# A change to a kernel

A Trainium2 kernel in Tile for eight cores. Each change is traced through the code before it is run; then its result is given, and at the end why.

## The inputs

From the reference program:

~~~python
D_MODEL = 1024
BATCH = 1
SEQ = 512
DEPTH = 1
CHUNK = 64
MIX_WIDTH = D_MODEL
LRU_WIDTH = MIX_WIDTH // 2
ATT_WIDTH = MIX_WIDTH - LRU_WIDTH
LRU_BLOCKS = 8
LRU_BLOCK_W = LRU_WIDTH // LRU_BLOCKS
CONV_W = 4
LRU_C = 8.0
ATT_HEADS = 8
ATT_HEAD_DIM = ATT_WIDTH // ATT_HEADS
Q_BLOCK = 128
D_FF = -(-8 * D_MODEL // (3 * 256)) * 256
IN_COLS = 2 * LRU_WIDTH + 3 * ATT_WIDTH
EPS = 1e-6
CONV_WIDTH = D_MODEL // 2
CONV_GROUPS = 8
CONV_K = 3
ATTN_HEADS = 8
HEAD_DIM = 64
ATTN_WIDTH = ATTN_HEADS * HEAD_DIM
N_BRANCH = 2
FFN_HIDDEN = 2816
FFN_CONV_K = 3
IN_SPLITS = (CONV_WIDTH, CONV_WIDTH, CONV_WIDTH, ATTN_WIDTH, ATTN_WIDTH, ATTN_WIDTH, ATTN_HEADS, N_BRANCH * D_MODEL)
IN_WIDTH = sum(IN_SPLITS)
_drawn_inputs = setup_float32
def setup_float32(seed=0):
    out = dict(first_inputs(seed))
    for name, value in second_inputs(seed + 1).items():
        if name != "x":
            out[name + "_2"] = value
    return out
def setup_float32(seed=0):
    import zlib
    import numpy as np
    out = dict(_drawn_inputs(seed))
    spreads = {}
    factors = {'b_rg': 8.0,
     'b_ig': 8.0,
     'norm_mix_g_2': 2.859,
     'b_gate_2': 8.0,
     'norm_ffn_g_2': 12.461,
     'norm_f_g_2': 7.704}
    for name, (base, spread) in spreads.items():
        noise = np.random.default_rng([zlib.crc32(name.encode()), seed]).standard_normal(out[name].shape)
        drawn = base * np.exp(spread * noise) if base else spread * noise
        out[name] = __import__('jax').numpy.asarray(drawn.astype(out[name].dtype))
    for name, factor in factors.items():
        out[name] = (out[name] * factor).astype(out[name].dtype)
    return out
def setup_inputs():
    return {k: jnp.asarray(v).astype(jnp.bfloat16) for k, v in setup_float32(0).items()}
~~~

## The kernel

This version passes the check below. Parts that the changes do not touch are left out, as marked.

~~~python
import concourse.bass as bass
from concourse import mybir
AF = mybir.ActivationFunctionType
OP = mybir.AluOpType
AX = mybir.AxisListType
BF = mybir.dt.bfloat16
F32 = mybir.dt.float32
GROUPS = [list(range(8))]
EPS = 1e-6
def input_shard_spec():
    return {"x": (None, ("core_a", "core_b", "hbm"), None)}
def kernel(tc, ins, outs):
    nc = tc.nc
    with tc.sbuf_pool(name="sb", bufs=1) as sb, tc.sbuf_pool(name="wk", bufs=2) as wk, \
            tc.psum_pool(name="pp", bufs=7) as pp, tc.psum_pool(name="pw", bufs=1) as pw:
        Kernel(tc, nc, ins, outs[0], sb, wk, pp, pw).run()
class Kernel:
    def __init__(self, tc, nc, ins, out, sb, wk, pp, pw):
        self.tc, self.nc, self.ins, self.out = tc, nc, ins, out
        self.sb, self.wk, self.pp, self.pw = sb, wk, pp, pw
        self.nwarm = 0
        self.flight = []
    def ps(self, name):
        return self.pp.tile([128, 512], F32, name=name, tag="ps")
    def warm(self, n, rhs=None):
        rhs = self.pt[:] if rhs is None else rhs
        cols = 1
        for d in rhs.shape[1:]:
            cols *= d
        p = self.pw.tile([128, 512], F32, name=f"warm{self.nwarm}", tag="warm")
        self.nwarm += 1
        for _ in range(n):
            self.nc.tensor.matmul(p[:, 0:cols], self.ident[:], rhs, start=True, stop=True)
    def pump(self, mm, n):
        for _ in range(n):
            c = self.stream.pop(0)
            c(mm)
    def t(self, shape, dt, name, **kw):
        return self.sb.tile(shape, dt, name=name, **kw)
    def w(self, shape, dt, name, tag):
        return self.wk.tile(shape, dt, name=name, tag=tag)
    def consts(self):
        nc = self.nc
        g = nc.gpsimd
        self.ident = self.t([128, 128], BF, "ident")
        g.memset(self.ident[:], 0.0)
        g.affine_select(out=self.ident[:], in_=self.ident[:], pattern=[[-1, 128]], compare_op=OP.not_equal,
                        fill=1.0, base=0, channel_multiplier=1)
        self.ones = self.t([128, 128], BF, "ones")
        g.memset(self.ones[:], 1.0 / 1024)
        self.epst = self.t([128, 1], F32, "epst")
        g.memset(self.epst[:], EPS)
        self.onesb = self.t([128, 128], BF, "onesb")
        g.memset(self.onesb[:], 0.0)
        g.memset(self.onesb[0:64, 0:64], 1.0 / 512)
        g.memset(self.onesb[64:128, 64:128], 1.0 / 512)
        self.nones = self.t([128, 128], BF, "nones")
        g.memset(self.nones[:], -1.0)
        self.ntri = self.t([128, 128], BF, "ntri")
        g.affine_select(out=self.ntri[:], in_=self.nones[:], pattern=[[-1, 128]], compare_op=OP.is_ge,
                        fill=0.0, base=0, channel_multiplier=1)
        self.pt = self.t([128, 512], BF, "pt")
        g.memset(self.pt[:], 1.0)
        self.pones = self.pt[:, 128:256]
        g.affine_select(out=self.pt[:, 0:128], in_=self.pt[:, 0:128], pattern=[[1, 128]], compare_op=OP.is_ge,
                        fill=0.0, base=0, channel_multiplier=-1)
        self.cmask = self.t([128, 128], BF, "cmask")
        g.memset(self.cmask[:], 0.0)
        g.affine_select(out=self.cmask[:], in_=self.cmask[:], pattern=[[-1, 128]], compare_op=OP.is_ge,
                        fill=-1e30, base=0, channel_multiplier=1)
        self.kmask = self.t([128, 128], BF, "kmask")
        g.memset(self.kmask[:], 0.0)
        g.affine_select(out=self.kmask[:], in_=self.kmask[:], pattern=[[1, 128]], compare_op=OP.is_gt,
                        fill=-1e30, base=0, channel_multiplier=-1)
        self.tiny = self.t([128, 1], F32, "tiny")
        g.memset(self.tiny[:], 1e-36)
        self.sel = self.t([33, 128], BF, "sel")
        g.memset(self.sel[:], 0.0)
        g.memset(self.sel[0:1, :], 1.0)
        g.memset(self.sel[32:33, :], 1.0)
        self.tsc = self.t([128, 2], F32, "tsc")
        g.memset(self.tsc[64:128, 0:1], 0.7978845608028654)
        g.memset(self.tsc[64:128, 1:2], 0.0)
    def loads(self):
        nc, ins = self.nc, self.ins
        S = nc.sync
        self.pid = pid = nc.sync.partition_id()
        self.xin = self.t([64, 1024], BF, "xin")
        nc.scalar.dma_start(out=self.xin[:], in_=ins["x"][0])
        self.voff = {}
        self.va = self.t([8, 128], BF, "va")
        nc.scalar.dma_start(out=self.va[:], in_=ins["norm_mix"][0].rearrange("(k p) -> k p", p=128))
        self.wi = self.t([128, 8, 5, 64], BF, "wi")
        self.wsrc = ins["w_in"][0].rearrange("(k p) (b n) -> p k b n", p=128, b=5)
        vl = self.vl = self.t([8, 64], BF, "vl")
        for i, b in enumerate((0, 1, 2, 3)):
            S.dma_start(out=self.wi[:, :, i, :], in_=self.wsrc[:, :, b, bass.ds(pid * 64, 64)])
        for a, e, src in ((7, 8, ins["lru_lambda"][:, bass.ds(pid * 64, 64)]),
                          (0, 4, ins["conv_w"][0][:, bass.ds(pid * 64, 64)]), (4, 5, ins["conv_b"][:, bass.ds(pid * 64, 64)]),
                          (5, 6, ins["b_rg"][0][bass.ds(pid, 1), :]), (6, 7, ins["b_ig"][0][bass.ds(pid, 1), :])):
            S.dma_start(out=vl[a:e, :], in_=src)
    def vec_loads(self):
        ins, G = self.ins, self.nc.gpsimd
        pid = G.partition_id()
        self.wg = self.t([64, 2, 64], BF, "wg")
        for i, nm in enumerate(("w_rg", "w_ig")):
            G.dma_start(out=self.wg[:, i, :], in_=ins[nm][0][bass.ds(pid, 1)].rearrange("a c d -> c (a d)"))
        self.vr1, self.vr2 = self.t([16, 128], BF, "vr1"), self.t([37, 128], BF, "vr2")
        G.memset(self.vr2[:], 0.0)
        self.cf = self.t([6, 352], BF, "cf")
        self.bf_bc = self.t([128, 1], BF, "bf_bc")
        G.dma_start(out=self.vr1[0:8, 0:64], in_=ins["norm_lru_out"][0].rearrange("(k p) -> k p", p=64))
        G.dma_start(out=self.vr1[0:8, 64:128], in_=ins["norm_att_out"][0].rearrange("(k p) -> k p", p=64))
        G.dma_start(out=self.vr1[8:16, :], in_=ins["norm_ffn"][0].rearrange("(k p) -> k p", p=128))
        self.voff = {"gy": (1, 0), "norm_ffn": (1, 8), "b_gate": (2, 32), "cmw": (2, 34)}
        for i, (nm, ap) in enumerate((("norm_final", ins["norm_final"]), ("norm_mix_g_2", ins["norm_mix_g_2"][0]),
                                      ("norm_ffn_g_2", ins["norm_ffn_g_2"][0]), ("norm_f_g_2", ins["norm_f_g_2"]))):
            self.voff[nm] = (2, 8 * i)
            G.dma_start(out=self.vr2[8 * i:8 * i + 8, :], in_=ap.rearrange("(k p) -> k p", p=128))
        G.dma_start(out=self.cf[:],
                    in_=ins["conv_ffn_w_2"][0].rearrange("k (b n) -> (k b) n", b=2)[:, bass.ds(pid * 352, 352)])
        G.dma_start(out=self.bf_bc[:], in_=ins["b_f_2"][:, bass.ds(pid, 1)].to_broadcast([128, 1]))
        G.dma_start(out=self.vr2[32:34, :], in_=ins["b_gate_2"][0].rearrange("(b c) -> b c", c=128)[bass.ds(pid * 2, 2), :])
        G.dma_start(out=self.vr2[34:37, 0:64], in_=ins["conv_mix_w_2"][0][:, bass.ds(pid * 64, 64)])
    def dma(self, out, in_, after, window):
        d = self.nc.sync.dma_start(out=out, in_=in_)
        for dep in [after] + self.flight[-window:1 - window]:
            self.tc.add_manual_dep(d.ins, dep.ins.name,
                                   mybir.DependencyInfo(mybir.DependencyClass.Sync, mybir.DependencyReason.DATA),
                                   reason="pace")
        self.flight.append(d)
        return d
    def build_stream(self):
        ins, pid = self.ins, self.pid
        st = self.stream = []
        add = lambda o, i, w=3: st.append(lambda mm: self.dma(o(), i, mm, w))
        W = {}
        self.W = W
        def tile(name, shape, tag=None):
            def get():
                if name not in W:
                    W[name] = self.t(shape, BF, name, tag=tag or name)
                return W[name]
            return get
        def pair(name, w0, w1, tag=None, win=3):
            g = tile(name, [128, 8, 1024], tag)
            for s in range(0, 8, 2):
                for h, w in enumerate((w0, w1)):
                    add(lambda g=g, h=h, s=s: g()[h * 64:h * 64 + 64, s:s + 2, :],
                        w.rearrange("(s p) d -> p s d", p=64)[:, s:s + 2, :], win)
        def ffn_in(name, w):
            g = tile(name, [128, 8, 736], "wfi")
            src = w.rearrange("(k p) (b n) -> p k b n", p=128, b=2)
            for k in range(0, 8, 2):
                for b in range(2):
                    add(lambda g=g, k=k, b=b: g()[:, k:k + 2, 384 * b:384 * b + 352],
                        src[:, k:k + 2, b, bass.ds(pid * 352, 352)], 4)
        def ffn_out(name, w, wins, order):
            src = w.rearrange("(r c) d -> r c d", r=8)
            for j in order:
                nq = 8 if j < 2 else 6
                g = tile(f"{name}{j}", [128, nq, 1024], f"wfo{j}")
                cuts = (0, 4, 8) if j == order[-1] and name == "wd" else (0, nq)
                for a, e in zip(cuts, cuts[1:]):
                    for r in range(8):
                        add(lambda g=g, r=r, a=a, e=e: g()[r * 16:r * 16 + 16, a:e, :],
                            src[r, j * 128 + a * 16:j * 128 + e * 16, :].rearrange("(q p) d -> p q d", p=16),
                            wins[j] if len(cuts) == 2 else wins[j] + 2)
        add(lambda: self.wi[:, :, 4, :], self.wsrc[:, :, 4, bass.ds(pid * 64, 64)], 4)
        pair("wo", ins["w_out"][0][0:512], ins["w_out"][0][512:1024], win=4)
        ffn_in("wfi", ins["w_ffn_in"][0])
        ffn_out("wfo", ins["w_ffn_out"][0], (4, 4, 4), (0, 2, 1))
        w = ins["w_in_2"][0].rearrange("(k p) n -> p k n", p=128)
        g = tile("w2", [128, 8, 5, 64])
        gv = tile("wvf", [128, 8, 65])
        for i, b in enumerate((0, 3, 1, 4)):
            add(lambda g=g, i=i: g()[:, :, i, :], w[:, :, bass.ds(pid * 64 + b * 512, 64)])
        add(lambda: gv()[:, :, 0:64], w[:, :, bass.ds(pid * 64 + 5 * 512, 64)])
        add(lambda: gv()[:, :, 64:65], w[:, :, bass.ds(pid + 3072, 1)])
        add(lambda g=g: g()[:, :, 4, :], w[:, :, bass.ds(pid * 64 + 2 * 512, 64)])
        g = tile("w2g", [128, 8, 256])
        add(lambda g=g: g()[:, 0:4], w[:, 0:4, bass.ds(pid * 256 + 3080, 256)])
        add(lambda g=g: g()[:, 4:8], w[:, 4:8, bass.ds(pid * 256 + 3080, 256)])
        pair("wca", ins["w_out_conv_2"][0], ins["w_out_attn_2"][0], win=4)
        g = tile("wo2", [128, 8, 1024], "wo")
        src = ins["w_o_2"][0].rearrange("(s p) d -> p s d", p=128)
        for q in range(8):
            add(lambda g=g, q=q: g()[:, q:q + 1, :], src[:, q:q + 1, :], 4)
        ffn_in("wup", ins["w_up_2"][0])
        ffn_out("wd", ins["w_down_2"][0], (4, 3, 4), (0, 2, 1))
    def vec_a(self):
        nc = self.nc
        p = self.ps("vpa")
        nc.tensor.matmul(p[:, 0:8], self.va[:], self.ident[0:8, 0:8], start=True, stop=True)
        self.vta = self.t([128, 8], F32, "vta")
        nc.vector.tensor_copy(self.vta[:], p[:, 0:8])
    def vec_l(self, p):
        nc = self.nc
        for h in range(2):
            nc.tensor.matmul(p[64 * h:64 * h + 64, 0:8], self.vl[:], self.ident[0:8, 0:8], start=True, stop=True)
        self.vtl = self.t([128, 8], F32, "vtl")
        nc.vector.tensor_copy(self.vtl[:], p[:, 0:8])
    def vec_b1(self):
        nc = self.nc
        p = self.ps("vps1")
        nc.tensor.matmul(p[:, 0:16], self.vr1[:], self.ident[0:16, 0:16], start=True, stop=True)
        self.vt1 = self.t([128, 16], F32, "vt1")
        nc.vector.tensor_copy(self.vt1[:], p[:, 0:16])
    def vec_b2(self):
        nc = self.nc
        p = self.ps("vps2")
        nc.tensor.matmul(p[:, 0:37], self.vr2[:], self.ident[0:37, 0:37], start=True, stop=False)
        for j in (2, 0, 1):
            n = 128 if j < 2 else 96
            nc.tensor.matmul(p[0:n, 40 + 6 * j:46 + 6 * j], self.cf[:, j * 128:j * 128 + n], self.ident[0:6, 0:6],
                             start=False, stop=(j == 1))
        self.vt2 = self.t([128, 58], F32, "vt2")
        nc.vector.tensor_copy(self.vt2[:, 0:37], p[:, 0:37])
        nc.vector.tensor_copy(self.vt2[:, 40:52], p[:, 40:52])
        nc.vector.tensor_copy(self.vt2[0:96, 52:58], p[0:96, 52:58])
    def vec_b3(self):
        nc, G = self.nc, self.nc.gpsimd
        g1 = self.v("norm_final", 8)
        self.g12 = self.t([128, 8], F32, "g12")
        G.tensor_tensor(self.g12[:], g1, self.v("norm_mix_g_2", 8), op=OP.mult)
        gs = self.t([128, 8], F32, "gs")
        G.tensor_tensor(gs[:], g1, g1, op=OP.mult)
        self.onesg = self.t([128, 8, 128], BF, "onesg")
        G.tensor_tensor(self.onesg[:], self.ones[:].unsqueeze(1).to_broadcast([128, 8, 128]),
                        gs[:].unsqueeze(2).to_broadcast([128, 8, 128]), op=OP.mult)
        self.dgf = {}
        for b, j in ((1, 1), (0, 2), (1, 2)):
            n = 128 if j < 2 else 96
            d = self.dgf[b, j] = self.t([n, 3, n], BF, f"dgf{b}{j}")
            for i in range(3):
                c = 40 + 6 * j + 2 * i + b
# ... lines 237 to 239 left out
    def v(self, name, n=1, k=0, rows=128):
        i, o = self.voff[name]
        return (self.vt1 if i == 1 else self.vt2)[0:rows, o + k:o + k + n]
    def acts(self, name):
        self.nc.scalar.preload_act_table_set(name)
    def bc_k(self, ap):
        return ap.unsqueeze(2).to_broadcast([128, 8, 64])
    def bc_t(self, ap):
        return ap.unsqueeze(1).to_broadcast([128, 8, 64])
    def small(self, name):
        return self.w([128, 64], F32, name, "small")
    def rsqrt(self, p, out, name):
        nc = self.nc
        n = p.shape[0]
        l = self.small(name + "l")[0:n, 0:p.shape[1]]
        nc.scalar.activation(l, p, AF.Ln, bias=self.epst[0:n, 0:1])
        nc.scalar.activation(out, l, AF.Exp, scale=-0.5)
    def norm(self, x3, g, ones, name):
        nc = self.nc
# ... lines 259 to 270 left out
        for i in range(4):
            h = self.w([128, 2, 64], BF, f"{name}h{i}", f"h{i}")
            nc.vector.tensor_tensor(h[:], xg[:, 2 * i:2 * i + 2, :], r[:].unsqueeze(1).to_broadcast([128, 2, 64]),
                                    op=OP.mult)
            hs.append(h)
        return hs
    def residual(self, xo, xn, po, g, name, scale=None):
        nc = self.nc
        hs, sq = [], []
        for i in range(2):
            h4 = slice(4 * i, 4 * i + 4)
            if scale is None:
                nc.vector.tensor_tensor(xn[:, h4], xo[:, h4], po[i], op=OP.add)
            else:
                nc.vector.scalar_tensor_tensor(xn[:, h4], po[i], scale, xo[:, h4], op0=OP.mult, op1=OP.add)
            for q in (2 * i, 2 * i + 1):
                h = self.w([128, 2, 64], BF, f"{name}h{q}", f"h{q}")
                nc.vector.tensor_tensor(h[:], xn[:, 2 * q:2 * q + 2],
                                        g[:, 2 * q:2 * q + 2].unsqueeze(2).to_broadcast([128, 2, 64]), op=OP.mult)
                hs.append(h)
            s = self.w([128, 4, 64], BF, f"{name}sq{i}", f"sq{i}")
# ... lines 292 to 294 left out
    def mean(self, p, lhs, sq):
        for k in range(8):
            mm = self.nc.tensor.matmul(p, lhs(k), sq[k // 4][:, k % 4, :], start=(k == 0), stop=(k == 7))
        return mm
    def mean_t(self, p, sq, stop=True):
        for k in range(8):
            self.nc.tensor.matmul(p, sq[k // 4][:, k % 4, :], self.ones[:, 0:1], start=(k == 0), stop=(k == 7))
    def gather(self, hs, name, buf, r=None):
# ... lines 303 to 307 left out
        if r is not None:
            V = self.nc.vector
# ... lines 310 to 314 left out
            def bring():
                R = self.t([128, 8, 64], F32, f"{name}R", tag="R")
                p = self.pw.tile([128, 512], F32, name=f"{name}pR", tag="warm")
                self.nc.tensor.matmul(p[:], self.sel[:], Rr[:].rearrange("p s t -> p (s t)"), start=True, stop=True)
                self.nc.scalar.copy(R[:].rearrange("p s t -> p (s t)"), p[:])
                return R, Rr
        self.sends(pairs, repeat="R p f -> S p R f")
        return (lambda k: hall[k // kq][:, :, (k % kq) * 64:(k % kq) * 64 + 64]), bring
    def sends(self, pairs, **kw):
        outs = [o for o, _ in pairs]
        with self.tc.collective(replica_groups=GROUPS, shared_outs=outs, sems=len(pairs)) as cc:
            incs = [cc.remote_dma_broadcast_einops(o, i, remote_sem=cc.sems[n], **kw) for n, (o, i) in enumerate(pairs)]
            for n, (o, _) in enumerate(pairs):
                cc.wait_inc(cc.sems[n], incs[n], acquire=[o])
    def a2a(self, y, name, tag, n=128):
        r = self.t([128, 8, 64], BF, name, tag=tag)
        self.sends([(r[0:n, :, :], y[0:n, :].rearrange("p (s f) -> p s f", s=8))], rearrange="R p S f -> S p R f")
        return r
    def proj(self, p, hk, lhs, ks, M=128):
        for k in ks:
            mm = self.nc.tensor.matmul(p[0:M, :], lhs(k), hk(k), start=(k == 0), stop=(k == 7))
        return mm
    def tok_proj(self, pv3, hk, w, ks):
        for k in ks:
            for tt in range(4):
                for h in range(2):
                    mm = self.nc.tensor.matmul(pv3[h * 64:h * 64 + 64, tt, :], hk(k)[:, 2 * tt + h, :], w(k),
                                               start=(tt == 0 and k == 0), stop=(tt == 3 and k == 7))
        return mm
    def out_proj(self, w, ks, name):
        p = [self.ps(f"{name}{i}")[:, 0:256].rearrange("p (m t) -> p m t", m=4) for i in range(2)]
        n = len(ks)
        for h in range(2):
            for i, mv in enumerate(ks):
                for m in range(4):
                    mm = self.nc.tensor.matmul(p[h][:, m, :], w(i, 4 * h + m), mv, start=(i == 0 and m == 0),
                                               stop=(i == n - 1 and m == 3))
        return p, mm
    def run(self):
        nc = self.nc
        E = mybir.EngineType
        self.consts()
        with self.tc.manual_schedule(engines={E.PE, E.Activation, E.SP, E.DVE, E.Pool}):
            self.body()
    def body(self):
# ... lines 360 to 362 left out
        W = self.W
# ... lines 364 to 366 left out
        V, A = nc.vector, nc.scalar
# ... lines 368 to 372 left out
        V.tensor_scalar(s2[:, 1:2], s2[:, 1:2], 1.0 / 1024, EPS, op0=OP.mult, op1=OP.add)
        A.activation(s2[:, 2:3], s2[:, 0:1], AF.Ln, scale=1.0 / 1024, bias=s2[:, 1:2])
        A.activation(s2[:, 3:4], s2[:, 2:3], AF.Exp, scale=-0.5)
        i64 = self.ident[0:64, 0:64]
        dr = self.t([64, 2, 64], BF, "dr")
# ... lines 378 to 381 left out
        for hf in range(2):
# ... lines 383 to 387 left out
            for q in range(2):
                h = self.w([128, 2, 64], BF, f"n0h{2 * hf + q}", f"h{2 * hf + q}")
                k0 = 4 * hf + 2 * q
                V.tensor_tensor(h[:], p3[:, 2 * q:2 * q + 2],
                                self.vta[:, k0:k0 + 2].unsqueeze(2).to_broadcast([128, 2, 64]), op=OP.mult)
                hs.append(h)
        hk, _ = self.gather(hs, "hall0", 0)
# ... lines 395 to 409 left out
                               [ys[i // 2][:, i % 2, :] for i in range(8)], "po1")
        x1 = self.t([128, 8, 64], F32, "x1")
        hs, sq = self.residual(xT, x1, po, self.v("norm_ffn", 8), "n1")
        p = self.ps("n1ms")
        self.warm(2)
        self.mean(p[:, 0:64], lambda k: self.ones[:], sq)
        r = self.small("n1r")
        self.rsqrt(p[:, 0:64], r[:], "n1")
        self.acts("silu_and_others")
        hk, bring = self.gather(hs, "hall1", 1, r)
        po = self.ffn(hk, bring, "wfi", "wfo", "f1", None)
        x2 = self.t([128, 8, 64], F32, "x2", tag="x2")
        hs, sq = self.residual(x1, x2, po, self.g12, "n2")
        hk, bring, x3 = self.double_norm(x2, hs, sq)
        x4 = self.t([128, 8, 64], F32, "x4", tag="a")
        po = self.mix2(hk, bring)
        hs, sq = self.residual(x3, x4, po, self.v("norm_ffn_g_2", 8), "n4", 0.5)
        p = self.ps("n4ms")
        self.warm(2)
        self.mean(p[:, 0:64], lambda k: self.ones[:], sq)
        r = self.small("n4r")
        self.rsqrt(p[:, 0:64], r[:], "n4")
        self.acts("silu_and_others")
        hk, bring = self.gather(hs, "hall3", 1, r)
        self.warm(2, self.wide(hs))
        po = self.ffn(hk, bring, "wup", "wd", "f2", "cfw")
        assert not self.stream, len(self.stream)
        x5 = self.t([128, 8, 64], F32, "x5", tag="tri")
        hs, sq = self.residual(x4, x5, po, self.v("norm_f_g_2", 8), "n5")
        self.finish(hs, sq)
    def wide(self, hs):
        return hs[0][:].unsqueeze(1).to_broadcast([128, 4, 2, 64])
    def double_norm(self, x2, hs, sq):
        nc = self.nc
        A, V, G = nc.scalar, nc.vector, nc.gpsimd
        p1, p2 = self.ps("n2ms"), self.ps("n3ms")
        self.warm(2)
        self.mean(p1[:, 0:64], lambda k: self.ones[:], sq)
        self.mean(p2[:, 0:64], lambda k: self.onesg[:, k, :], sq)
        rr = self.t([128, 64], F32, "rr")
        r1 = self.t([128, 64], F32, "r1")
        V.tensor_scalar(rr[:], p1[:, 0:64], EPS, EPS * EPS, op0=OP.mult, op1=OP.add)
        V.tensor_tensor(rr[:], rr[:], p2[:, 0:64], op=OP.add)
        A.activation(rr[:], rr[:], AF.Ln)
        A.activation(rr[:], rr[:], AF.Exp, scale=-0.5)
        A.activation(r1[:], p1[:, 0:64], AF.Ln, bias=self.epst[:, 0:1])
        A.activation(r1[:], r1[:], AF.Exp, scale=-0.5)
        hk, bring = self.gather(hs, "hall2", 0, rr)
        x3 = self.t([128, 8, 64], F32, "x3", tag="xT")
        G.tensor_tensor(x3[:], x2[:], self.bc_k(self.v("norm_final", 8)), op=OP.mult)
        G.tensor_tensor(x3[:], x3[:], self.bc_t(r1[:]), op=OP.mult)
        return hk, bring, x3
    def finish(self, hs, sq):
        nc = self.nc
        ob = self.t([64, 4, 8, 256], BF, "oall", tag="wo")
        osb = [self.t([64, 256], BF, f"osb{i}", tag=("ra0", "ra1", "ra2", "gr0")[i]) for i in range(4)]
        pf = [self.ps(f"pf{i}") for i in range(4)]
        pm = self.ps("n5ms")
        def flip(i):
            for k in range(2):
                nc.tensor.matmul(pf[i][0:64, k * 128:(k + 1) * 128], hs[i][:, k, :], self.ident[:], start=(k == 0),
                                 stop=(k == 1))
        flip(0), flip(1)
        self.mean_t(pm[0:64, 0:1], sq)
        flip(2), flip(3)
        r = self.t([64, 1], F32, "r5")
        self.rsqrt(pm[0:64, 0:1], r[:], "n5")
        for i in range(4):
            if i % 2:
                nc.scalar.activation(osb[i][:], pf[i][0:64, 0:256], AF.Copy, scale=r[:, 0:1])
            else:
                nc.vector.tensor_scalar(osb[i][:], pf[i][0:64, 0:256], r[:, 0:1], None, op0=OP.mult)
        self.sends([(ob[:, i], osb[i][:]) for i in range(4)], repeat="R p f -> S p R f")
        for i in range(4):
            nc.sync.dma_start(out=self.out[0].rearrange("(r p) f -> p r f", p=64)[:, :, i * 256:(i + 1) * 256], in_=ob[:, i])
    def mix1(self, hk):
        nc, ins, wi = self.nc, self.ins, self.wi
        V, A = nc.vector, nc.scalar
        LO, HI = range(4), range(4, 8)
        pX, pl, pQ, pK, pG, pxc, pv = (self.ps(n) for n in ("pX", "vpl", "pQ", "pK", "pG", "pxc", "pv"))
        pv3 = pv[:, 0:256].rearrange("p (t d) -> p t d", t=4)
        lV = lambda k: wi[:, k, 4, :]
        def part(ps, b, ks):
            for k in ks:
                for o, p in enumerate(ps):
                    mm = nc.tensor.matmul(p[64 * o:64 * o + 64, :], wi[:, k, b + o, :], hk(k), start=(k == 0),
                                          stop=(k == 7))
            return mm
        for q in range(4):
            ks = range(2 * q, 2 * q + 2)
            mm = part((pX, pG), 0, ks)
            if q == 0:
                self.pump(mm, 21)
                part((pQ, pK), 2, ks)
                self.vec_l(pl)
                self.lru_params()
                self.acts("exp_and_others")
                dg = self.t([128, 2, 2, 64], BF, "dg")
                for i in range(2):
                    for o in range(2):
                        w = slice(64 * o, 64 * o + 64)
                        V.tensor_scalar(dg[w, i], self.ident[w, w].unsqueeze(1).to_broadcast([64, 2, 64]),
                                        self.vtl[w, i + 2 * o:i + 2 * o + 1], None, op0=OP.mult)
                hb = self.t([128, 1], F32, "hb")
                V.tensor_scalar(hb[0:64, :], self.vtl[0:64, 5:6], 0.5, None, op0=OP.mult)
                V.tensor_scalar(hb[64:128, :], self.vtl[64:128, 6:7], 0.5, None, op0=OP.mult)
            elif q != 2:
                part((pQ, pK), 2, range(2 * q - 2 * (q == 3), 2 * q + 2))
        xp = self.t([128, 515], BF, "xp")
        V.memset(xp[0:64, 0:3], 0.0)
        V.memset(xp[64:128, 0:1], 0.0)
        qT, kT = self.t([128, 512], BF, "qT"), self.t([128, 512], BF, "kT")
        A.copy(xp[0:64, 3:515], pX[0:64, :])
        V.tensor_copy(xp[64:128, 1:513], xp[0:64, 3:515])
        V.tensor_scalar(qT[64:128, :], pQ[0:64, :], 0.125, None, op0=OP.mult)
        A.copy(kT[64:128, :], pK[64:128, :])
        F = lambda nm: self.t([64, 512], F32, nm)
        ti, a, a2, hl = (F(n) for n in ("ti", "a", "a2", "hl"))
        tri, thg, g2 = (self.t([128, 512], F32, n) for n in ("tri", "thg", "g2"))
        tr = tri[0:64, :]
        lg = pG[64:128, :]
        P = nc.gpsimd
        gi = g2[64:128, :]
        for i in range(2):
            mm = nc.tensor.matmul(pxc[:], dg[:, i].rearrange("p a c -> p (a c)"), xp[:, i:i + 512], start=(i == 0),
                                  stop=(i == 1))
        Z = {n: self.ps(n) for n in ("z1", "z2", "z0")}
        where = {0: ("z0", 0), 1: ("z1", 0), 2: ("z2", 0), 3: ("z1", 384)}
        zv = {j: Z[n][:, o:o + 512 - 128 * j] for j, (n, o) in where.items()}
        for j, st in ((1, True), (3, False), (2, True), (0, True)):
            nc.tensor.matmul(zv[j], kT[64:128, j * 128:(j + 1) * 128], qT[64:128, j * 128:512], start=st, stop=False)
        for j, sp_ in ((1, False), (3, True), (2, True), (0, True)):
            nc.tensor.matmul(zv[j][:, 0:128], self.ident[:], self.kmask[:], start=False, stop=sp_)
        A.activation(gi, lg, AF.Square)
        P.tensor_scalar(gi, gi, 0.044715, 1.0, op0=OP.mult, op1=OP.add)
        na = self.t([128, 1280], F32, "na")
        sp = self.t([128, 1280], BF, "sp")
        part = {"z1": (0, 512), "z2": (512, 256), "z0": (768, 512)}
        def clip(n):
            o, w = part[n]
            V.tensor_scalar(na[:, o:o + w], Z[n][:, 0:w], 30.0, None, op0=OP.min)
        xc = self.t([128, 512], BF, "xc")
        V.tensor_scalar(xc[:], pxc[:], self.vtl[:, 4:5], None, op0=OP.add)
        clip("z1"), clip("z2"), clip("z0")
        pri = self.ps("pri")
        mm = nc.tensor.matmul(pri[:], self.wg[:].rearrange("p a d -> p (a d)"), xc[0:64, :], start=True, stop=True)
        self.tok_proj(pv3, hk, lV, range(8))
        self.warm(8)
        vS = self.t([128, 4, 64], BF, "vS")
        sv = self.sv
        ns = sv[:, 2:3]
        A.activation(tri[:], pri[:], AF.Tanh, scale=0.5, bias=hb[:, 0:1])
        A.activation(na[:, 0:768], na[:, 0:768], AF.Exp)
        A.activation(a[:], tr, AF.Exp, scale=ns, bias=ns)
        V.scalar_tensor_tensor(ti[:], tri[64:128, :], 1.0, xc[64:128, :], op0=OP.add, op1=OP.mult)
        V.tensor_tensor(tri[64:128, :], gi, lg, op=OP.mult)
        A.activation(na[:, 768:1280], na[:, 768:1280], AF.Exp)
        A.activation(thg[:], tri[:], AF.Tanh, scale=self.tsc[:, 0:1], bias=self.tsc[:, 1:2])
        th, tg = thg[0:64, :], thg[64:128, :]
        self.acts("natural_log_exp_and_others")
        A.activation(na[:, 0:768], na[:, 0:768], AF.Ln, bias=1.0)
        A.activation(na[:, 768:1280], na[:, 768:1280], AF.Ln, bias=1.0)
        V.tensor_tensor(a2[:], a[:], a[:], op=OP.mult)
        V.scalar_tensor_tensor(a2[:], a2[:], 1.0, th, op0=OP.add, op1=OP.mult)
        V.tensor_copy(vS[:], pv3)
        V.scalar_tensor_tensor(gi, tg, 1.0, lg, op0=OP.add, op1=OP.mult)
        for n in ("z1", "z2", "z0"):
            o, w = part[n]
            V.tensor_tensor(sp[:, o:o + w], Z[n][:, 0:w], na[:, o:o + w], op=OP.max)
        A.activation(a2[:], a2[:], AF.Ln, bias=self.tiny[0:64, 0:1])
        A.activation(a2[:], a2[:], AF.Exp, scale=0.5)
        spv = {1: sp[:, 0:384], 3: sp[:, 384:512], 2: sp[:, 512:768], 0: sp[:, 768:1280]}
        at = self.t([128, 1280], BF, "at")
        atv = {1: at[:, 0:384], 3: at[:, 384:512], 2: at[:, 512:768], 0: at[:, 768:1280]}
        Sb = {n: self.ps("s" + n) for n in ("z1", "z2", "z0")}
        zv = {j: Sb[n][:, o:o + 512 - 128 * j] for j, (n, o) in where.items()}
        for j, st in ((1, True), (3, False), (2, True), (0, True)):
            nc.tensor.matmul(zv[j], kT[64:128, j * 128:(j + 1) * 128], qT[64:128, j * 128:512], start=st, stop=False)
        def suffix(j, stop):
            n = 512 - 128 * j
            nc.tensor.matmul(zv[j][:, 0:128], self.ident[:], self.kmask[:], start=False, stop=False)
            for jj in range(3, j, -1):
                nc.tensor.matmul(zv[j][:, n - (512 - 128 * jj):n], self.nones[:], spv[jj], start=False, stop=False)
            nc.tensor.matmul(zv[j], self.ntri[:], spv[j], start=False, stop=stop)
        self.warm(4)
        suffix(3, False)
        suffix(2, True)
        suffix(1, True)
        A.activation(at[:, 512:768], Sb["z2"][:, 0:256], AF.Exp)
        A.activation(at[:, 0:512], Sb["z1"][:], AF.Exp)
        suffix(0, True)
        A.activation(at[:, 768:1280], Sb["z0"][:], AF.Exp)
        V.scalar_tensor_tensor(ti[:], ti[:], 0.5, a2[:], op0=OP.mult, op1=OP.mult)
        V.tensor_tensor_scan(hl[:], a[:], ti[:], 0.0, op0=OP.mult, op1=OP.add)
        y = self.t([128, 512], BF, "y1")
        V.scalar_tensor_tensor(y[0:64, :], gi, 0.5, hl[:], op0=OP.mult, op1=OP.mult)
        pya = self.ps("pya")
        for j in (3, 2, 1, 0):
            nc.tensor.matmul(pya[64:128, j * 128:(j + 1) * 128], vS[:, j, :], atv[j][:, 0:128], start=(j == 3), stop=False)
            if j < 3:
                nc.tensor.matmul(pya[64:128, (j + 1) * 128:512], vS[:, j, :], atv[j][:, 128:], start=False, stop=(j == 0))
        self.pump(A.copy(y[64:128, :], pya[64:128, :]), 6)
        return y
    def lru_params(self):
        nc = self.nc
        sv = self.sv = self.t([64, 4], F32, "sv")
        lam = self.vtl[0:64, 7:8]
        nc.vector.tensor_scalar(sv[:, 1:2], lam, -1.0, 30.0, op0=OP.mult, op1=OP.min)
        nc.scalar.activation(sv[:, 0:1], sv[:, 1:2], AF.Exp)
        nc.scalar.activation(sv[:, 0:1], sv[:, 0:1], AF.Ln, bias=1.0)
        nc.vector.scalar_tensor_tensor(sv[:, 1:2], lam, -1.0, sv[:, 0:1], op0=OP.mult, op1=OP.max)
        nc.vector.tensor_scalar(sv[:, 2:3], sv[:, 1:2], -4.0, None, op0=OP.mult)
        nc.vector.tensor_scalar(self.tsc[0:64, 0:1], sv[:, 1:2], 4.0, None, op0=OP.mult)
        nc.vector.tensor_scalar(self.tsc[0:64, 1:2], sv[:, 1:2], 4.0, None, op0=OP.mult)
    def ffn(self, hk, bring, wname, oname, name, conv):
        nc = self.nc
        wi = self.W[wname]
        A, V = nc.scalar, nc.vector
        W = [128, 128, 96]
        G, U = {}, {}
        acts = {}
        def lhs(b, j):
            return lambda k: wi[:, k, 384 * b + j * 128:384 * b + j * 128 + 128]
        def scaled(p, n, name, tag):
            u = self.w([128, 512], F32, name, tag)
            V.tensor_tensor(u[0:n, :].rearrange("p (s t) -> p s t", s=8), p[0:n, :].rearrange("p (s t) -> p s t", s=8),
                            r3[0:n], op=OP.mult)
            return u
        def act_silu(g, n):
            A.activation(g[0:n, :], g[0:n, :], AF.Silu)
        def last_tap(b, j, u):
            n = W[j]
            t = self.w([128, 512], F32, f"{name}t{b}{j}", f"cv{b}")
            A.activation(t[0:n, :], u[0:n, :], AF.Copy, scale=self.vt2[0:n, 44 + 6 * j + b:45 + 6 * j + b])
            return u, t
        def mid_tap(b, j, ut):
            m = self.w([128, 512], F32, f"{name}m{b}{j}", f"cv{b}")
            A.activation(m[:], ut[0][:], AF.Copy, scale=self.vt2[:, 42 + 6 * j + b:43 + 6 * j + b])
            return m
        def conv_b(b, j, ut, i):
            n, (u, t) = W[j], ut
            c = 40 + 6 * j + 2 * i + b
            V.scalar_tensor_tensor(t[0:n, 2 - i:512], u[0:n, 0:510 + i], self.vt2[0:n, c:c + 1], t[0:n, 2 - i:512],
                                   op0=OP.mult, op1=OP.add)
        def product(j, g, u, eng=None):
            n = W[j]
            acts[j] = self.w([128, 512], BF, f"{name}a{j}", f"act{j % 2}")
            (eng or V).tensor_tensor(acts[j][0:n, :], g[0:n, :], u[0:n, :], op=OP.mult)
        nc.gpsimd.tensor_copy(wi[:, :, 352:384], wi[:, :, 704:736])
        for j in range(2):
            G[j], U[j] = self.ps(f"{name}g{j}"), self.ps(f"{name}u{j}")
        pa, pb = self.ps(f"{name}a"), self.ps(f"{name}b")
        s8 = lambda ap: ap.rearrange("p (s t) -> p s t", s=8)
        def rest():
            self.proj(pa, hk, lhs(0, 2), range(8))
            for k in range(8):
                for h in range(2):
                    mm = nc.tensor.matmul(pb[64 * h:64 * h + 64, 0:256], wi[:, k, 640:704], hk(k)[:, 4 * h:4 * h + 4, :],
                                          start=(k == 0), stop=(k == 7))
        def rest_g(o3):
            V.tensor_tensor(o3[0:96], s8(pa[0:96, :]), r3[0:96], op=OP.mult)
        def rest_u(o3):
            V.tensor_tensor(o3[64:96], s8(pa[96:128, :]), r3[96:128], op=OP.mult)
            for h in range(2):
                o = slice(64 * h, 64 * h + 64)
                V.tensor_tensor(o3[0:64, 4 * h:4 * h + 4], pb[o, 0:256].rearrange("p (s t) -> p s t", s=4),
                                r3[o, 4 * h:4 * h + 4], op=OP.mult)
        def up_proj(b, j):
            return self.proj((G, U)[b][j], hk, lhs(b, j), range(8))
        for q in range(4):
            ks = range(2 * q, 2 * q + 2)
            if q == 3:
                r3 = bring()[0][:]
            self.proj(G[0], hk, lhs(0, 0), ks)
            if q == 0 and not conv:
                self.vec_b3()
            mm = self.proj(U[0], hk, lhs(1, 0), ks)
            if q == 0:
                self.pump(mm, 28 if conv else 21)
        if conv:
            ub = {}
            for i, (b, j) in enumerate(((1, 1), (0, 2), (1, 2))):
                u = ub[b, j] = self.t([W[j], 514], BF, f"ub{b}{j}", tag=("xp", "prod", "sp")[i])
                nc.gpsimd.memset(u[:, 0:2], 0.0)
            def conv_pe(b, j):
                n, p = W[j], self.ps(f"{name}c{b}{j}")
                for i in range(3):
                    nc.tensor.matmul(p[0:n, :], self.dgf[b, j][:, i, :], ub[b, j][:, i:i + 512], start=(i == 0),
                                     stop=(i == 2))
                return p
            g0, u0 = (scaled(p[0], W[0], f"{name}p{i}0", f"pr{i}") for i, p in enumerate((G, U)))
            g0, u0 = last_tap(0, 0, g0), last_tap(1, 0, u0)
            rest()
            t1 = [mid_tap(b, 0, u) for b, u in enumerate((g0, u0))]
            conv_b(0, 0, g0, 0), conv_b(1, 0, u0, 0)
            for (_, t), m in zip((g0, u0), t1):
                nc.gpsimd.tensor_tensor(t[:, 1:512], t[:, 1:512], m[:, 0:511], op=OP.add)
            act_silu(g0[1], 128)
            rest_g(s8(ub[0, 2][:, 2:514]))
            up_proj(0, 1)
            rest_u(s8(ub[1, 2][:, 2:514]))
            product(0, g0[1], u0[1])
            g1 = last_tap(0, 1, scaled(G[1], W[1], f"{name}p01", "pr0"))
            g2 = conv_pe(0, 2)
            up_proj(1, 1)
            sg2 = self.w([128, 512], F32, f"{name}sg", "pr1")
            A.activation(sg2[0:96, :], g2[0:96, :], AF.Silu)
            u2 = conv_pe(1, 2)
            conv_b(0, 1, g1, 1)
            conv_b(0, 1, g1, 0)
            act_silu(g1[1], 128)
            V.tensor_tensor(s8(ub[1, 1][:, 2:514]), s8(U[1][:]), r3, op=OP.mult)
            u1 = conv_pe(1, 1)
            product(2, sg2, u2)
            product(1, g1[1], u1)
        else:
            rest()
            up_proj(0, 1)
            up_proj(1, 1)
            for j in (0, 2, 1):
                n = W[j]
                g = self.w([128, 512], F32, f"{name}p{j}", "pr0")
                u = self.w([128, 512], F32, f"{name}u{j}", "cv0")
                if j == 2:
                    rest_g(s8(g[0:96, :]))
                else:
                    V.tensor_tensor(s8(g[:]), s8(G[j][:]), r3, op=OP.mult)
                act_silu(g, n)
                if j == 2:
                    rest_u(s8(u[0:96, :]))
                else:
# ... lines 741 to 757 left out
    def mix2(self, hk, bring):
        nc, W, w2 = self.nc, self.W, self.W["w2"]
        V, A, G = nc.vector, nc.scalar, nc.gpsimd
# ... lines 761 to 767 left out
        for q in range(4):
# ... lines 769 to 775 left out
            if q == 2:
                R, Rr = bring()
                RT = R[:]
# ... lines 779 to 786 left out
        def gate_mm(b, p, ks):
            self.proj(p, hk, lambda k: W["w2g"][:, k, b * 128:(b + 1) * 128], ks)
# ... lines 789 to 801 left out
        V.tensor_scalar(fa, fs, 30.0, None, op0=OP.min)
        A.activation(fa, fa, AF.Exp)
        A.activation(fa, fa, AF.Ln, bias=1.0)
        self.acts("exp_and_others")
        for h in range(2):
            V.tensor_tensor(vS[hv[h]], pv3[h][:, :, 0:64], rt[hv[h], :].unsqueeze(2).to_broadcast([64, 4, 64]), op=OP.mult)
        V.tensor_tensor(fm, fs, fa, op=OP.max)
        fh = self.t([128, 2, 4], BF, "fh")
        V.tensor_copy(fh[:, 0], fm)
        V.tensor_tensor(fh[:, 1], fm, fh[:, 0], op=OP.subtract)
        V.scalar_tensor_tensor(s8(qT[64:128, :]), s8(pA[64:128, :]), 0.125, RT[64:128], op0=OP.mult, op1=OP.mult)
        for jj in range(3):
            for hl in range(2):
                nc.tensor.matmul(pfx[0:1, jj + 1:4], self.pones[:, 0:1], fh[:, hl, jj:jj + 1].to_broadcast([128, 3 - jj]),
                                 start=(jj == 0 and hl == 0), stop=(jj == 2 and hl == 1))
        gate_mm(0, pg0, range(2))
        V.tensor_tensor(s8(kT[64:128, :]), s8(pB[64:128, :]), RT[64:128], op=OP.mult)
        cbs, ccs = self.t([64, 512], F32, "cbs", tag="hl"), self.t([64, 512], F32, "ccs", tag="a2")
        A.copy(cbs[:], pA[0:64, :])
        A.copy(ccs[:], pB[0:64, :])
# ... lines 822 to 825 left out
        fb = self.t([128, 2, 4, 128], BF, "fb", tag="thg")
        A.copy(fb[:, 0], fg[:].unsqueeze(2).to_broadcast([128, 4, 128]))
        V.tensor_copy(fb[:, 1], f4[:, 3, :].unsqueeze(2).to_broadcast([128, 4, 128]))
        G.tensor_tensor(ccs[:], ccs[:], R2[:], op=OP.mult)
        G.tensor_tensor(s8(cbs[:]), s8(cbs[:]), RT[0:64], op=OP.mult)
        gb = [self.t([128, 512], BF, f"gb{b}", tag=("sp", "at")[b]) for b in range(2)]
        def gate_act(b, pg, eng):
            ge = self.w([128, 512], F32, f"ge{b}", f"pr{b}")
            V.tensor_tensor(s8(ge[:]), s8(pg[:]), RT, op=OP.mult)
            A.activation(ge[:], ge[:], AF.Tanh, scale=0.5, bias=self.hbg[:, b:b + 1])
            eng.tensor_scalar(gb[b][:], ge[:], 1.0, None, op0=OP.add)
        P, S = {}, {}
# ... lines 838 to 852 left out
        def softmax(i):
            n, s = 128 * (i + 1), S[i]
            st = self.t([128, 4], F32, f"st{i}")
            V.reduce_max(st[:, 0:1], s[:, 0:n], axis=AX.X, negate=True)
            pe = pe4[:, i]
            A.activation(pe[:, 0:n], s[:, 0:n], AF.Exp, bias=st[:, 0:1], accum_out=st[:, 1:2])
            return n, st, pe
        def weights(i, n, st, pe):
            V.reciprocal(st[:, 2:3], st[:, 1:2])
            V.tensor_scalar(pe[:, 0:n], pe[:, 0:n], st[:, 2:3], None, op0=OP.mult)
            P[i] = pe
# ... lines 864 to 878 left out
        pya = self.ps("pya2")
        pt4 = self.t([128, 4, 512], BF, "pt4", tag="na")
        for j, nm, c0, first, last in ((3, "pt13", 384, True, False), (2, "pt2", 0, True, True),
                                       (1, "pt13", 0, False, True), (0, "pt0", 0, True, True)):
# ... lines 883 to 931 left out
~~~

## The check

Each version is built for the chip and then run in the instruction-level simulator with its race detector on. The run must end, and the outputs must be finite and agree with the reference within bounds. A version can fail by a data race, a semaphore race, a deadlock, NaN or inf, wrong values, a read of memory that it has not written, or a refusal by the build. The simulator fills memory that was never written with NaN and refuses most reads of bytes that still belong to an earlier tile. Tile gives a tile its slot at its first write; tiles of one tag take their slots in the order in which the code first writes them, while other ready work may be reordered; a deadlock over slots is found when the kernel is built.

## Change 1, to the kernel above

~~~diff
--- before.py
+++ after.py
@@ -72,8 +72,6 @@
         g.memset(self.kmask[:], 0.0)
         g.affine_select(out=self.kmask[:], in_=self.kmask[:], pattern=[[1, 128]], compare_op=OP.is_gt,
                         fill=-1e30, base=0, channel_multiplier=-1)
-        self.tiny = self.t([128, 1], F32, "tiny")
-        g.memset(self.tiny[:], 1e-36)
         self.sel = self.t([33, 128], BF, "sel")
         g.memset(self.sel[:], 0.0)
         g.memset(self.sel[0:1, :], 1.0)
@@ -567,17 +565,16 @@
         A.activation(thg[:], tri[:], AF.Tanh, scale=self.tsc[:, 0:1], bias=self.tsc[:, 1:2])
         th, tg = thg[0:64, :], thg[64:128, :]
         self.acts("natural_log_exp_and_others")
-        A.activation(na[:, 0:768], na[:, 0:768], AF.Ln, bias=1.0)
-        A.activation(na[:, 768:1280], na[:, 768:1280], AF.Ln, bias=1.0)
+        A.activation(na[:, 0:512], na[:, 0:512], AF.Ln, bias=1.0)
+        A.activation(na[:, 512:1280], na[:, 512:1280], AF.Ln, bias=1.0)
         V.tensor_tensor(a2[:], a[:], a[:], op=OP.mult)
         V.scalar_tensor_tensor(a2[:], a2[:], 1.0, th, op0=OP.add, op1=OP.mult)
+        P.tensor_scalar(a2[:], a2[:], 0.0, 0.5, op0=OP.max, op1=OP.pow)
         V.tensor_copy(vS[:], pv3)
         V.scalar_tensor_tensor(gi, tg, 1.0, lg, op0=OP.add, op1=OP.mult)
         for n in ("z1", "z2", "z0"):
             o, w = part[n]
             V.tensor_tensor(sp[:, o:o + w], Z[n][:, 0:w], na[:, o:o + w], op=OP.max)
-        A.activation(a2[:], a2[:], AF.Ln, bias=self.tiny[0:64, 0:1])
-        A.activation(a2[:], a2[:], AF.Exp, scale=0.5)
         spv = {1: sp[:, 0:384], 3: sp[:, 384:512], 2: sp[:, 512:768], 0: sp[:, 768:1280]}
         at = self.t([128, 1280], BF, "at")
         atv = {1: at[:, 0:384], 3: at[:, 384:512], 2: at[:, 512:768], 0: at[:, 768:1280]}
~~~

### Trace

1. The hunks in order. Hunk 1 drops the tile `tiny` ([128, 1] F32, 4 bytes of data per partition, pool `sb`) and its Pool memset. Hunk 2, first part: the two in-place Ln calls on `na` [128, 1280] F32 move their cut from column 768 to column 512. Hunk 2, second part: a Pool `tensor_scalar` on `a2` [64, 512] F32 with max 0.0 then pow 0.5, in place, placed between two DVE instructions. Hunk 2, third part: the ScalarE Ln and Exp on `a2` go away. No other pool tag, PSUM bank or explicit semaphore changes.

2. Does any printed line still read `self.tiny`? The only reader printed was `bias=self.tiny[0:64, 0:1]`, removed in hunk 2. The `rsqrt` helper uses `self.epst`, which stays. Parts of body, ffn, gather, norm, residual, vec_b3 and mix2 are left out, and no unseen read is assumed. The space only shrinks.

3. Do the Ln pieces still cover `na` exactly once? Before: 0..767 and 768..1279. After: 0..511 and 512..1279. Widths are 512 + 768 = 1280, with no overlap and no hole. An overlap would apply Ln(1+x) twice; none exists.

4. Is each Ln input written first? `clip("z1")` writes 0..511, `clip("z2")` 512..767 and `clip("z0")` 768..1279. Exp runs on 0..767 and then 768..1279, both ahead of the Ln calls in ScalarE's code. The second Ln, 512..1279, spans the outputs of both Exps, so it needs both; Tile's access history records those overlaps. ScalarE's queue is also strict FIFO.

5. Readers of `na`: the loop takes z1 (0, 512), z2 (512, 256), z0 (768, 512). z1 needs the first Ln; z2 and z0 need the second. Each overlap is a recorded dependency from ScalarE to DVE. The new cut matches the z1 boundary, so z1's max may start earlier. PSUM banks `Z[n]` are read as before, and the Ln calls do not touch PSUM.

6. The new Pool instruction: who writes `a2` before it? `V.tensor_tensor(a2[:], a[:], a[:]...)`, then the DVE `scalar_tensor_tensor` with `th`. Both cover all [64, 512]. Pool waits on the second DVE write through Tile's RAW tracking. Operands are SBUF only: `F("a2")` comes from `self.t`, so the no-PSUM rule for GpSimd is kept. Both scalars are immediates.

7. Could the eight Q7 cores cross each other? The Trainium skill's GPSIMD Engine Reference says core k serves partitions 16k..16k+15 and that consecutive Pool instructions are not a barrier. Input and output are the same tile at partitions 0..63, so cores 0..3 each read and write their own rows. The preceding Pool instruction here writes `gi`, partitions 64..127 of `g2`, a different tile.

8. Who reads `a2` next? `V.scalar_tensor_tensor(ti[:], ti[:], 0.5, a2[:]...)`. Formerly it waited for ScalarE's Exp; now it waits for Pool's completion, again a tracked RAW. The later tile `ccs` with tag "a2" is first written in mix2, after this reader, so the slot release includes both accessors.

9. Is there a cycle with engines in code order? Pool: the `gi` polynomial, then pow. Pow needs DVE's `a2`, which needs `th`, which needs ScalarE's Tanh, which needs DVE's `tri[64:128]`, which needs the `gi` polynomial, earlier on Pool. DVE reaches `ti` × `a2` after `vS`, gi and the three max operations, none of which needs pow. The chain ends; no cycle.

10. Values: `a` = exp(ns(tr+1)) with ns = -4·softplus, and `th` = tanh(4·softplus·(tr+1)) = (1-a²)/(1+a²). The product (1+a²)·th is 1-a², nonnegative up to rounding. Max with 0.0 clears a small negative from the Tanh table, then 0.5 power is the square root. At zero it gives 0, where the old code gave sqrt(1e-36) = 1e-18; negligible. A NaN from a negative base is closed by `op0=OP.max`.

11. Does removing ScalarE's pair break a table set? `natural_log_exp_and_others` is still requested before the Ln calls, and the Exps into `at` follow under the same set, which holds exp and ln.

12. Is pow accepted on Pool? The Trainium skill does not say; nothing printed forbids it, and the form is the `tensor_scalar` already issued on Pool for `gi` with different operators. This is a residual doubt, not a finding.

13. No fault was found. The riskiest new access is Pool's in-place rewrite of `a2` between DVE's write and DVE's read; it is closed by Tile's tracking of both accesses, with `op0=OP.max` closing the numerical side. The forecast is that the version passes.

Verdict before the run: it passes the check (chance of passing: 88 in 100).

### Result

The version was refused by the build.

~~~text
AssertionError: tensor_scalar on nc.gpsimd: op0=max and op1=pow must each be one of bypass, add, subtract, mult, max, min, is_equal, is_gt, is_ge, is_le, is_lt, the Pool engine's TENSOR_SCALAR op set (neuron-cc: NCC_IXCG966 "Instruction engine check failed (Pool)"; a bit-vector op pair is a Vector-engine-only form there, NCC_IBIR766). not_equal and the bit-vector ops run on nc.vector.tensor_scalar; divide, pow, mod and abs_max on neither engine's tensor_scalar
~~~

## Why change 1 failed

Another version passed the same check. Against the failing version:

~~~diff
--- before.py
+++ after.py
@@ -72,6 +72,8 @@
         g.memset(self.kmask[:], 0.0)
         g.affine_select(out=self.kmask[:], in_=self.kmask[:], pattern=[[1, 128]], compare_op=OP.is_gt,
                         fill=-1e30, base=0, channel_multiplier=-1)
+        self.half = self.t([64, 1], F32, "half")
+        g.memset(self.half[:], 0.5)
         self.sel = self.t([33, 128], BF, "sel")
         g.memset(self.sel[:], 0.0)
         g.memset(self.sel[0:1, :], 1.0)
@@ -569,7 +571,7 @@
         A.activation(na[:, 512:1280], na[:, 512:1280], AF.Ln, bias=1.0)
         V.tensor_tensor(a2[:], a[:], a[:], op=OP.mult)
         V.scalar_tensor_tensor(a2[:], a2[:], 1.0, th, op0=OP.add, op1=OP.mult)
-        P.tensor_scalar(a2[:], a2[:], 0.0, 0.5, op0=OP.max, op1=OP.pow)
+        P.tensor_tensor(a2[:], a2[:], self.half[:].to_broadcast([64, 512]), op=OP.pow)
         V.tensor_copy(vS[:], pv3)
         V.scalar_tensor_tensor(gi, tg, 1.0, lg, op0=OP.add, op1=OP.mult)
         for n in ("z1", "z2", "z0"):
~~~

The refused instruction is the one the change adds: `P.tensor_scalar(a2[:], a2[:], 0.0, 0.5, op0=OP.max, op1=OP.pow)`, with `P = nc.gpsimd`. The message states the rule: on that engine both `op0` and `op1` must belong to a list running from bypass, add, subtract, mult, max, min to the comparisons is_equal through is_lt. `OP.max` is in the list; `OP.pow` is not. The assertion fires while the kernel is being built, so the simulator never runs and no value is compared. The message adds that pow is on neither engine's `tensor_scalar`, so the same form on `nc.vector` would be refused as well.

The rule comes from the message. The kernel's earlier Pool `tensor_scalar` on `gi` uses `OP.mult` and `OP.add`, both listed, which is why it builds.

The repair's second hunk replaces the instruction with `P.tensor_tensor(..., op=OP.pow)`, and its first hunk supplies the exponent from `self.half`, set to 0.5 over [64, 1] and broadcast to [64, 512]. That cures the refusal by using a form the builder accepts rather than silencing the check. It also drops the clamp at 0.0; the passing run shows that the check's inputs did not need it.

On a chip. The build refuses this version, so no program exists and nothing reaches a chip.

The trace in hindsight. Step 12 reached the deciding place and went wrong. It asked "Is pow accepted on Pool?" and answered "nothing printed forbids it, and the form is the `tensor_scalar` already issued on Pool for `gi` with different operators". Legality was assumed to belong to the form, while the operators are what changed: `gi` uses `OP.mult` and `OP.add`. The step recorded "a residual doubt, not a finding", yet the forecast took the absence of a rule as permission. No printed use of `OP.pow` exists in the old kernel, and the code already took square roots through Ln and Exp; both marked the operator as unproven. Certainty needed knowledge of the engine's operator set.

Step 6 is incomplete for the same reason: it checked memory and immediates but not the operators. Step 10's arithmetic stands, yet "A NaN from a negative base is closed by `op0=OP.max`" was said of an instruction that cannot be built. Step 13 inherits the error: its "No fault was found" and its forecast are false, and the riskiest new thing was the operator `OP.pow`, not the in-place rewrite of `a2`. Steps 2 and 3 hold: the Ln cut covers 512 + 768 = 1280 columns, and `tiny` has no other printed reader.

To carry over. When a change moves arithmetic to a Pool `tensor_scalar`, check `op0` and `op1` each against that engine's operator set; another `tensor_scalar` on Pool with different operators proves nothing about `OP.pow`.
